# A change to a kernel

A Trainium2 kernel in raw Bass. Each change is traced through the code before it is run; then its result is given, and at the end why.

## The inputs

From the reference program:

~~~python
D_MODEL = 1024
BATCH = 1
SEQ = 256
DEPTH = 2
MEM_LEN = 256
RNN_WIDTH = D_MODEL
RNN_BLOCKS = 4
RNN_BLOCK = RNN_WIDTH // RNN_BLOCKS
CONV_WIDTH = 4
LRU_C = 8.0
HEAD_DIM = 64
N_Q_HEADS = D_MODEL // HEAD_DIM
N_KV_HEADS = 2
GROUP = N_Q_HEADS // N_KV_HEADS
ATTN_WIDTH = N_Q_HEADS * HEAD_DIM
KV_WIDTH = N_KV_HEADS * HEAD_DIM
WINDOW = 128
BLOCK = 128
ROPE_THETA = 500000.0
ROT_DIM = HEAD_DIM // 4
IN_COLS = 2 * RNN_WIDTH + ATTN_WIDTH + 2 * KV_WIDTH + 2 * D_MODEL
CROSS_HEADS = 4
CROSS_HEAD_DIM = D_MODEL // CROSS_HEADS
CROSS_WIDTH = CROSS_HEADS * CROSS_HEAD_DIM
D_FF = -(-8 * D_MODEL // (3 * 256)) * 256
LN_EPS = 1e-5
DEEPNORM_ALPHA = (2 * DEPTH) ** 0.25
DEEPNORM_BETA = (8 * DEPTH) ** -0.25
NEG_INF = -1e30
DEPTH_2 = 1
GRID_W = 64
CTX_LEN = 256
MIX_W = D_MODEL
NA_HEADS = 8
NA_HEAD_DIM = 64
NA_W = NA_HEADS * NA_HEAD_DIM
NA_KH = 8
NA_KW = 16
SGU_GROUPS = 8
SGU_W = MIX_W - NA_W
SGU_GROUP_DIM = SGU_W // SGU_GROUPS
SGU_CHUNK = 128
N_GROUPS = 4
def setup_inputs(seed=0):
    out = dict(first_inputs(seed))
    for name, value in second_inputs(seed + 1).items():
        if name != "x":
            out[name + "_2"] = value
    return out
def setup_inputs(seed=0):
    import zlib
    import numpy as np
    out = dict(_drawn_inputs(seed))
    spreads = {}
    factors = {'conv_b': 6.834,
     'b_rg': 42.13,
     'b_ig': 28.933,
     'sinks': 8.0,
     'q_gain_2': 8.0,
     'k_gain_2': 8.0,
     'rpb_2': 8.0,
     'sgu_ln_2': 200.0,
     'sgu_b_2': 200.0,
     'out_gain_2': 70.4,
     'rg_b_2': 200.0,
     're_b_2': 200.0,
     'rg_w_2': 5.676,
     're_w_2': 6.408,
     'w1_2': 4.788,
     'w3_2': 4.336,
     'w2_2': 4.396}
    for name, (base, spread) in spreads.items():
        noise = np.random.default_rng([zlib.crc32(name.encode()), seed]).standard_normal(out[name].shape)
        drawn = base * np.exp(spread * noise) if base else spread * noise
        out[name] = __import__('jax').numpy.asarray(drawn.astype(out[name].dtype))
    for name, factor in factors.items():
        out[name] = (out[name] * factor).astype(out[name].dtype)
    return out
~~~

## The kernel

This version passes the check below. Parts that the changes do not touch are left out, as marked.

~~~python
from contextlib import ExitStack
import numpy as np
import concourse.bass as bass
from concourse import mybir
F = mybir.dt.float32
R = mybir.dt.float32r
ALU = mybir.AluOpType
ACT = mybir.ActivationFunctionType
AX = mybir.AxisListType
S = 256
D = 1024
DEPTH = 2
ALPHA = float((2 * DEPTH) ** 0.25)
LN_EPS = 1e-5
EPS = 1e-6
DFF = 2816
# ... lines 17 to 32 stand in the diff
                plan.append((a, e, r, 512, ((j * 256, 256), (a2, j * 256, 256))))
        def down(c):
            e, j = (l, c) if split is None else (c // split, c % split)
            plan.append((b, e, j * 256, 256, ((0, 1024),)))
        for c in range(n):
# ... lines 38 to 51 stand in the diff
        plan.append(("w_in", l, 0, 1024, ((3072, 256),)))
        plan.append(("w_rg", l, 0, 1024, ((0, 256),)))
        plan.append(("w_ig", l, 0, 1024, ((0, 256),)))
        for c in range(4):
            wide("w_in", l, 3328 + c * 512)
        for c in range(2):
            wide("w_br_rnn", l, c * 512)
        for c in range(4):
            wide("ckv_w", l, c * 512)
        for c in range(2):
# ... lines 62 to 82 stand in the diff
class Queue:
    def __init__(self, sem):
        self.sem, self.n, self.items, self.seen = sem, 0, [], {}
    def wait(self, tokens):
        for t in tokens:
            if t is None:
                continue
            if isinstance(t, list):
                self.wait(t)
                continue
            sem, value = t
            if self.seen.get(id(sem), 0) < value:
                self.seen[id(sem)] = value
                self.items.append(lambda e, sem=sem, value=value: e.wait_ge(sem, value))
    def put(self, fn, waits, inc=True):
        self.wait(waits)
        if inc:
            self.n += 1
            sem = self.sem
            self.items.append(lambda e: fn(e).then_inc(sem, 1))
            return (sem, self.n)
        self.items.append(fn)
        return None
    def last(self):
        return (self.sem, self.n)
def build(nc, ins, outs):
    ctx = ExitStack()
    with ctx:
        def sb(name, shape, dt=F):
            return ctx.enter_context(nc.sbuf_tensor(name, shape, dt))
        def sem(name):
            return ctx.enter_context(nc.semaphore(name))
        raw = sb("raw", [128, RAW, 2048])
        whs = sb("whs", [128, SPL, 2048], R)
        wls = sb("wls", [128, SPL, 2048], R)
        h = sb("h", [128, 2, D])
        P0 = [sb(f"P0{k}", [128, 8, S], R) for k in "hl"]
        P1 = [sb(f"P1{k}", [128, 8, S], R) for k in "hl"]
        memT = sb("memT", [128, 8, S])
        arena = sb("arena", [128, 6144])
        lnb = sb("lnb", [128, 2, D])
        ident = sb("ident", [128, 128])
        smask = sb("smask", [128, 256])
        rope = sb("rope", [128, 2, 2, 8])
        vec = sb("vec", [128, 2 * NVEC + 66])
        sink = sb("sink", [128, DEPTH, 16])
        sp8 = sb("sp8", [128, 2, 16])
        sm = sb("sm", [128, 704])
        mhalf = sb("mhalf", [128, 8])
        rw = sb("rw", [128, 8, 20])
        rwh = sb("rwh", [128, 8, 20], R)
# ... lines 134 to 140 stand in the diff
        tail = tail_room.enter_context(nc.sbuf_tensor("tail", [128, 16896 - 6144], F))
        banks = [ctx.enter_context(nc.psum_tensor(f"bank{i}", [128, 512], F)) for i in range(8)]
        PE, AC, VE, GP = (Queue(sem(n)) for n in ("s_pe", "s_act", "s_dve", "s_pool"))
        SP = Queue(None)
        s_raw = [sem(f"s_raw{i}") for i in range(RAW)]
        s_out = sem("s_out")
        def arr(off, *shape):
            n = 1
            for x in shape:
                n *= x
            v = tail[:, off - 6144:off - 6144 + n] if off >= 6144 else arena[:, off:off + n]
            if len(shape) == 2:
                v = v.rearrange("p (a b) -> p a b", a=shape[0])
            if len(shape) == 3:
                v = v.rearrange("p (a b c) -> p a b c", a=shape[0], b=shape[1])
            return v
        def mm(out, lhsT, rhs, start, stop, *w, inc=False, skip=False):
            return PE.put(lambda e: e.matmul(out, lhsT, rhs, start=start, stop=stop, skip_group_check=skip), w, inc)
        def tr(out, in_, *w, inc=False):
            n = in_.shape[0]
            return PE.put(lambda e: e.transpose(out, in_, ident[0:n, 0:n]), w, inc)
        def act(out, in_, func, *w, bias=0.0, scale=1.0, acc=None):
            if acc is None:
                return AC.put(lambda e: e.activation(out, in_, func, bias=bias, scale=scale), w)
            return AC.put(lambda e: e.activation(out, in_, func, bias=bias, scale=scale, accum_out=acc), w)
        def tt(out, a, b, op, *w):
            return VE.put(lambda e: e.tensor_tensor(out, a, b, op), w)
        def ts(out, a, s1, s2, op0, op1, *w):
            if s2 is None:
                return VE.put(lambda e: e.tensor_scalar(out, a, s1, None, op0), w)
            return VE.put(lambda e: e.tensor_scalar(out, a, s1, s2, op0, op1), w)
        def stt(out, a, s, b, op0, op1, *w):
            return VE.put(lambda e: e.scalar_tensor_tensor(out, a, s, b, op0, op1), w)
        def red(out, a, op, *w):
            return VE.put(lambda e: e.tensor_reduce(out, a, AX.X, op), w)
        def vcopy(out, a, *w):
            return VE.put(lambda e: e.tensor_copy(out, a), w)
# ... lines 178 to 186 left out
        def load(dst, src, *w, s=None):
            q = sem(s)
            SP.wait(w)
            SP.items.append(lambda e: e.dma_start(dst, src).then_inc(q, 16))
            return (q, 16)
        def rows_of(ap, n, off=0):
            return bass.AP(ap.tensor, off, [[0, 128], [1, n]])
# ... lines 194 to 197 left out
        def mm3(out, x, w, start, stop, *waits, inc=False, skip=False):
            mm(out, x[0], w[0], start, False, *waits, skip=skip)
            mm(out, x[0], w[1], False, False, skip=skip)
            return mm(out, x[1], w[0], False, stop, inc=inc, skip=skip)
        def split(pair, src, *w, free=None, mul=None):
# ... lines 203 to 209 left out
        plan = stream_plan()
        NU = len(plan)
# ... lines 212 to 219 left out
        raw_free = [None] * NU
        spl_free = [None] * len(order)
        split_tok = {}
        state = {"start": None, "half": 0, "slow": False, "dma": 0, "split": 0, "take": 0, "pace": 1, "n": 0}
        def here(n):
            return (s_raw[n % RAW], 16 * (n // RAW + 1))
        def emit_dma():
            while state["dma"] < NU:
                n = state["dma"]
                if n >= RAW and raw_free[n - RAW] is None:
                    return
                state["dma"] += 1
                SP.wait([raw_free[n - RAW] if n >= RAW else None])
                SP.items.append(lambda e, n=n: e.dma_start(raw[:, n % RAW, :], ins["ws"][n])
                                .then_inc(s_raw[n % RAW], 16))
        def split_half():
            i = state["split"]
# ... lines 237 to 242 stand in the diff
                if used[j] is not None and free is None:
                    return False
# ... lines 245 to 251 stand in the diff
            if f:
                state["split"] += 1
                split_tok[n] = [split_tok[n], tok]
                raw_free[n] = tok
                emit_dma()
            else:
                split_tok[n] = tok
            return True
        def pump():
            while split_half():
                pass
        def feed(k):
# ... lines 264 to 269 stand in the diff
            if n not in split_no:
                return n, raw[:, n % RAW, :].rearrange("p (k c) -> p k c", k=k), here(n)
            while state["split"] <= split_no[n]:
                assert split_half()
            return n, [x.rearrange("p (k c) -> p k c", k=k) for x in slots[slot_of[n][0]]], split_tok[n]
        def release(n, tok):
            if n in split_no:
                spl_free[split_no[n]] = tok
                if not state["slow"]:
                    pump()
            else:
                raw_free[n] = tok
                emit_dma()
        side = []
        def tick():
            state["n"] += 1
            if state["n"] % state["pace"] == 0 and side and next(side[0], "end") == "end":
                side.pop(0)
            if state["slow"]:
                feed(1)
        def finish_side():
            while side:
                if next(side[0], "end") == "end":
                    side.pop(0)
        bankfree = [[] for _ in range(8)]
        c_ident = load(ident[:, :], ins["ident"], s="d_ident")
        c_cond = load(sm[:, 640:656], ins["cond"], s="d_cond")
        xr = ins["x"].rearrange("a (t p) d -> p (a t) d", p=128)
        c_h = [load(h[:, t, :], xr[:, t, :], s=f"d_h{t}") for t in range(2)]
        SP.items.append(lambda e: e.dma_start(raw[:, 0, :], ins["ws"][0]).then_inc(s_raw[0], 16))
        state["dma"] = 1
        emit_dma()
        c_vec = load(vec[:, :], ins["vecs"], s="d_vec")
        ctm = lnb[:, :, :]
        c_mem = load(ctm, ins["mem"].rearrange("a (t p) d -> p (a t) d", p=128), s="d_mem")
        c_mask = load(smask[:, :], ins["smask"], s="d_mask")
        c_rope = load(rope[:, :, :, :], ins["rope"], s="d_rope")
        c_sink = load(sink[:, :, :].rearrange("p a b -> p (a b)"), rows_of(ins["sinks"], 32), s="d_sink")
# ... lines 308 to 313 stand in the diff
        fm_tmp = [None, None]
        def to_fm(src, t, ks, dst, *w, free=None, scale=None, shift=None, mul=None, tb=(7, 6), tmp=None):
            tok = []
            for g in range(0, len(ks), 4):
                i = (g // 4) % 2
                b = tb[(g // 4) % len(tb)]
                bank = banks[b]
                for j in range(4):
                    k = ks[g + j]
                    p = tr(bank[:, j * 128:(j + 1) * 128], src[:, k * 128:(k + 1) * 128],
                           c_ident, list(w), bankfree[b], inc=(j == 3))
                ps = bank[:, :].rearrange("p (a b) -> p a b", a=4)
                k = ks[g]
                ix = (slice(None), slice(k, k + 4), slice(t * 128, (t + 1) * 128))
                if not isinstance(dst, list):
                    v = copy_by(g // 4, dst[ix], ps, p, free)
# ... lines 330 to 333 left out
                else:
                    q = tmp[:, i * 512:(i + 1) * 512].rearrange("p (a b) -> p a b", a=4)
                    for j in range(4):
                        s_, b_ = scale[:, k + j:k + j + 1], (0.0 if shift is None else shift[:, k + j:k + j + 1])
# ... lines 338 to 346 left out
        def gemm_tm(name, srcs, bank_of, evac, cols=512, by_src=False):
            per = 2048 // cols
            units = [take(name, per) for _ in range(8 // per)]
            last = len(units) - 1
            for ui, i in ([(u, i) for i in range(len(srcs)) for u in range(last + 1)] if by_src else
                          [(u, i) for u in range(last + 1) for i in range(len(srcs))]):
                n, w, tok = units[ui]
# ... lines 354 to 366 left out
        def gemm_fm(name, x, ready, bank2, evac):
            units = [take(name, 4) for _ in range(2)]
            for ui, (n, w, tok) in enumerate(units):
                for ct in range(4):
                    b = bank2[ct // 2]
                    out = banks[b][:, (ct % 2) * 256:(ct % 2) * 256 + 256]
                    for kk in range(4):
                        k = ui * 4 + kk
                        m = mm3(out, part(w, slice(None), kk, slice(ct * 128, (ct + 1) * 128)),
                                part(x, slice(None), k), k == 0 and ct % 2 == 0, k == 7,
                                tok, ready, bankfree[b] if k == 0 else None, skip=True,
                                inc=(kk == 3 and ct % 2 == 1))
# ... lines 379 to 386 left out
        L = {"lnb": None, "P1": None, "h": [[c_h[0]], [c_h[1]]]}
# ... lines 388 to 405 left out
        def normalise(l, which, rs, gb, out, free, fm=True):
# ... lines 407 to 409 left out
            for t in range(2 if fm else 0):
                tok, turned[t] = to_fm(h[:, t, :], t, range(8), P0, rs[t], free=free, scale=vec[:, vo:vo + 8],
                                       shift=vec[:, vo + 8:vo + 16], tmp=arr(A_Q, 1024))
                out["t"].append(tok)
                yield
            for t in range(2):
                x = h[:, t, :]
                v = tt(x, x, lnb[:, 0, :], ALU.mult, rs[t], gb, turned[t])
                v = tt(x, x, lnb[:, 1, :], ALU.add, v)
                L["h"][t] = [v]
                L["lnb"] = v
                yield
# ... lines 422 to 464 stand in the diff
        V_CW, V_CB, V_RG, V_IG, V_LAM = 0, 32, 40, 48, 56
        def softplus_setup():
            lam = [vec[:, l * NVEC + V_LAM:l * NVEC + V_LAM + 8] for l in range(2)]
            y, z, z2, p, q = (smv(100 + 16 * i, 16) for i in range(5))
            for l in range(2):
                s_ = slice(8 * l, 8 * l + 8)
                a = act(y[:, s_], lam[l], ACT.Abs, c_vec)
                m = ts(q[:, s_], lam[l], -1.0, 0.0, ALU.mult, ALU.max, c_vec)
            a = act(y, y, ACT.Exp, a, scale=-1.0)
            v = ts(z, y, 2.0, None, ALU.add, None, a)
# ... lines 475 to 477 left out
            v = ts(p, z2, 1.0 / 19, 1.0 / 17, ALU.mult, ALU.add, v)
# ... lines 479 to 486 left out
        def mem_setup():
            M = {}
            toks = []
            for t in range(2):
                tok, p = to_fm(ctm[:, t, :], t, range(8), memT, c_mem, tb=(5, 4))
# ... lines 492 to 494 left out
        def mixer(l, ready, phase):
# ... lines 496 to 499 left out
            C = {}
# ... lines 501 to 541 left out
            def rotate():
                k3 = qkv[:, :, 0:1152].rearrange("p t (n d) -> p t n d", d=64)
                for t in range(2):
                    x1, x2 = k3[:, t, :, 0:8], k3[:, t, :, 8:16]
                    c, s_ = (bcast_mid(rope[:, t, i, :], 18) for i in range(2))
# ... lines 547 to 549 left out
                    a2 = tt(tmp[2], x2, c, ALU.mult, C.get("rot"))
                    b2 = tt(tmp[3], x1, s_, ALU.mult, C.get("rot"))
                    a = tt(x1, tmp[0], tmp[1], ALU.subtract, a, b, b2)
                    C["rot"] = tt(x2, tmp[2], tmp[3], ALU.add, a2, b2)
            def gates(name, dst, vb, key):
                n, w, tok = take(name, 8)
                for b4 in range(4):
# ... lines 557 to 561 left out
                    for ct in range(2):
                        f = 2 * b4 + ct
                        s_ = act(dst[:, f, :], banks[b][:, ct * 256:ct * 256 + 256], ACT.Sigmoid, m, phase,
# ... lines 565 to 572 left out
            def recurrence():
                for f in range(8):
                    a1 = act(tn[:, f, :], ra[:, f, :], ACT.Tanh, C["r"], phase, c_sp,
                             scale=sp8[:, 0, 8 * l + f:8 * l + f + 1])
                    a2 = act(ra[:, f, :], ra[:, f, :], ACT.Exp, a1, scale=sp8[:, 1, 8 * l + f:8 * l + f + 1])
                    if f % 2:
                        s_ = slice(f - 1, f + 1)
# ... lines 580 to 614 left out
            def attention():
# ... lines 616 to 643 left out
                def scores(i):
# ... lines 645 to 653 left out
                    s_ = Sb[i % 3].rearrange("p (a b) -> p a b", a=nh)
# ... lines 655 to 662 left out
                    for j in range(nh):
                        a = act(s_[:, j, :], s_[:, j, :], ACT.Exp, v, bias=nm[:, o + 2 * j:o + 2 * j + 1],
                                acc=den[:, o + 2 * j:o + 2 * j + 1])
                    exp_tok[i] = a
                def turn(i):
                    s_ = Sb[i % 3]
                    for j in range(4):
                        m = tr(banks[7][:, j * 128:(j + 1) * 128], s_[:, j * 128:(j + 1) * 128], exp_tok[i],
                               bankfree[7], inc=(j == 3))
                    sfree[i % 3] = m
                    a = copy_by(i, PTb[i % 2], banks[7][:, :].rearrange("p (a b) -> p a b", a=4), m,
                                ptfree[i % 2], e0)
                    bankfree[7] = [a]
                    pt_tok[i] = a
# ... lines 677 to 763 left out
            L["P1"] = PE.last()
            src = [(P0, t, mfm[t]) for t in range(2)]
            gemm_tm("w_out", src, lambda i: i, res_evac(rs, 0))
            gemm_tm("w_out", src, lambda i: 2 + i, res_evac(rs, 1), by_src=True)
            return C, gb, rs
        def cross(l, C, gb, rs):
            kT, v_tm = arr(6144, 8, 256), arr(8192, 2, D)
            qT, Pb = arr(0, 8, 256), arr(2048, 8, 256)
# ... lines 772 to 780 stand in the diff
                    f = c * 4 + j * 2
                    X[("q", f // 2)] = copy_by(j, qT[:, f:f + 2, :], ps, m, mend)
                    return [X[("q", f // 2)]]
                return evac
            for c in range(2):
                gemm_fm("cq_w", P0, N["t"], (2 * c, 2 * c + 1), q_evac(c))
            den, mx, nm = smv(256, 8), smv(264, 8), smv(272, 8)
            def attend():
                pt = {}
                ptfree = [None, None]
                def scores(t, hp):
                    b = 6 + t
                    for j in range(2):
                        hd = 2 * hp + j
                        for k in range(2):
                            m = mm(banks[b][:, j * 256:(j + 1) * 256], qT[:, 2 * hd + k, t * 128:(t + 1) * 128],
                                   kT[:, 2 * hd + k, :], k == 0, k == 1, C["k"], X[("q", hd)], bankfree[b],
                                   inc=(j == 1 and k == 1))
                    ps = banks[b][:, :].rearrange("p (a b) -> p a b", a=2)
# ... lines 800 to 809 left out
                def turn(hd):
                    b = 4 + hd % 2
                    for t in range(2):
                        for k in range(2):
                            m = tr(banks[b][:, (2 * k + t) * 128:(2 * k + t + 1) * 128],
                                   Pb[:, 4 * t + hd, k * 128:(k + 1) * 128], X[(t, hd // 2)], bankfree[b],
                                   inc=(t == 1 and k == 1))
                    a = copy_by(hd, PTb[hd % 2], banks[b][:, :].rearrange("p (a b) -> p a b", a=4), m,
                                ptfree[hd % 2], mend)
                    bankfree[b] = [a]
                    pt[hd] = a
                def weigh(hd):
# ... lines 822 to 829 left out
                    ps = banks[b][:, :].rearrange("p (a b) -> p a b", a=2)
# ... lines 831 to 838 left out
                turn(0)
                turn(1)
                yield
                for hd in range(2, 6):
                    weigh(hd - 2)
                    if hd < 4:
                        turn(hd)
                    if hd % 2:
                        yield
# ... lines 848 to 854 stand in the diff
            oT = [[X[("o", hd)] for hd in range(2)], [X[("o", hd)] for hd in range(2, 4)]]
            src = [(P1, t, oT) for t in range(2)]
            gemm_tm("co_w", src, lambda i: i, res_evac(rs, 0))
# ... lines 858 to 865 stand in the diff
            hb = arr(0, 4, 256)
            sb_ = arr(1024, 4, 256)
            start = now()
            done = {}
            def turn_hidden(c):
                p = c % 2
                for t in range(2):
                    for k in range(2):
                        m = tr(banks[7][:, (2 * k + t) * 128:(2 * k + t + 1) * 128],
                               hb[:, (2 * c + t) % 4, k * 128:(k + 1) * 128], done[("hid", c, t)], bankfree[7],
                               inc=(t == 1 and k == 1))
                done[("tr", c)] = m
                a = split(part(P1, slice(None), slice(2 * p, 2 * p + 2)),
                          banks[7][:, :].rearrange("p (a b) -> p a b", a=2), m, free=[start, done.get(("B", c - 2))])
                bankfree[7] = [a]
                done[("hT", c)] = a
            def up_chunk(c):
                units = [take(up, 4) for _ in range(2)]
                for ui, t in ((0, 0), (0, 1), (1, 0), (1, 1)):
                    b = 4 + (2 * c + t) % 3
                    n, w, tok = units[ui]
# ... lines 887 to 910 left out
            def down_chunk(c):
# ... lines 912 to 914 left out
                n, w, tok = take(down, 2)
# ... lines 916 to 942 left out
        Q = {"sq": None}
# ... lines 944 to 953 left out
        for l in range(DEPTH):
            C, gb, rs = mixer(l, hT, now())
            if l == DEPTH - 1:
                c_ctx = load(ctxr, ins["ctx"].rearrange("a (t p) d -> p (a t) d", p=128), C["attn_end"], s="d_ctx")
            tok = cross(l, C, gb, rs)
            if l == DEPTH - 1:
                Q["ph"] = now()
                def ctx_rows():
                    for t in range(2):
                        cn.append(rms_rows(2 + t, ctxr[:, t, :], D, ctxr[:, t, :], c_ctx))
# ... lines 964 to 966 left out
            done = mlp(NFC, "ffn_wi", "ffn_wo", tok, None)
            rs = {}
            for t in range(2):
                for n in range(2):
                    bankfree[2 * n + t] = ln_half(rs, t, n, banks[2 * n + t], done[("acc", t, n)])
            N = {}
# ... lines 973 to 996 stand in the diff
                    free=[L["P1"], v2, v1], tb=(7, 6), tmp=arr(A_Q, 1024))[0]
        kT, vt, qT = arr(6144, 4, 512), arr(8192, 4, 512), arr(5120, 4, 256)
        sqb = arr(4096, 512)
        nrm = [arr(512 * i, 512) for i in range(4)]
        ona = memT[:, 0:4, :].rearrange("p a b -> p (a b)").rearrange("p (t d) -> p t d", t=2)
        ub, vb = arr(A_Q, 2, 512), arr(A_Q + 1024, 2, 512)
        Z = {}
        def rms_heads(i, bank, m, dst, gain, kcol):
            ps = bank[:, :].rearrange("p (a b) -> p a b", a=8)
            a = act(sqb, bank[:, :], ACT.Square, m, ph, Z.get("sq"))
            s8, r8 = smv(216 + 8 * (i % 2), 8), smv(232 + 8 * (i % 2), 8)
            v = red(s8, sqb.rearrange("p (a b) -> p a b", a=8), ALU.add, a)
            Z["sq"] = v
            v = ts(s8, s8, 1.0 / 64, EPS, ALU.mult, ALU.add, v)
            g = gtt(r8, s8, mhalf[:, 0:8], ALU.pow, v)
            nb = nrm[i]
            v = tt(nb.rearrange("p (a b) -> p a b", a=8), ps, bcast(r8, 64), ALU.mult, g, Z.get(("n", i)), ph)
            def turn():
                yield
                b = 6 + i % 2
                for j in range(4):
                    t_ = tr(banks[b][:, j * 128:(j + 1) * 128], nb[:, j * 128:(j + 1) * 128], v, bankfree[b], inc=(j == 3))
                Z[("n", i)] = t_
                e_ = ts(dst[:, :, kcol:kcol + 128], banks[b][:, :].rearrange("p (a b) -> p a b", a=4), gain, None,
                        ALU.mult, None, t_, ph)
                bankfree[b] = [e_]
                Z["qk"] = e_
# ... lines 1024 to 1047 stand in the diff
                               free=[v1] + ph, tb=(5, 4), tmp=arr(A_Q, 1024))[0]
                yield
        side.append(x_fm())
        xsrc = [(P0, t, xT[t]) for t in range(2)]
        both = [(P1, t, cT[t]) for t in range(2)] + xsrc
        kcol = (256, 384, 0, 128)
        def v2_evac(i, bank, m):
# ... lines 1055 to 1061 stand in the diff
            def evac(i, bank, m):
                Z[key if key == "u" else (key, i)] = act(dst[:, i, :], bank[:, :],
                                                         ACT.Gelu_apprx_tanh if key == "u" else ACT.Copy, m, ph)
                return [AC.last()]
            return evac
        gemm_tm("w_in_2", xsrc, lambda i: i, gelu_evac(ub, "u"))
        finish_side()
        ph2 = now()
        Sb = [arr(512 * i, 512) for i in range(3)]
        PTb = [arr(1536 + 512 * i, 4, 128) for i in range(2)]
        mx2, nm2, dn2 = smv(256, 16), smv(272, 16), smv(288, 16)
        y2 = arr(2560, 2, D)
        sq = arr(A_Q + 2048, 512)
        ws = memT[:, 4:8, :].rearrange("p a b -> p (a b)").rearrange("p (a b) -> p a b", a=8)
        c_ws = load(ws, ins["sgu_w"], ph2, s="d_ws")
        lnw = arr(4608, 512)
        c_lnw = load(lnw, rows_of(ins["sgu_ln"], 512), ph2, s="d_lnw")
        Q["ph"] = ph2
        def attention2():
# ... lines 1081 to 1083 left out
            def scores(i):
# ... lines 1085 to 1089 left out
                s_ = Sb[i % 3]
# ... lines 1091 to 1097 left out
            def turn(i):
                for j in range(4):
                    m = tr(banks[7][:, j * 128:(j + 1) * 128], Sb[i % 3][:, j * 128:(j + 1) * 128], ex[i], bankfree[7],
                           inc=(j == 3))
                sfree[i % 3] = m
                a = act(PTb[i % 2], banks[7][:, :].rearrange("p (a b) -> p a b", a=4), ACT.Copy, m, ptfree[i % 2], ph2)
                bankfree[7] = [a]
                pt[i] = a
# ... lines 1106 to 1149 left out
        for t in range(2):
            Z["vs", t] = act(vb[:, t, :], vb[:, t, :], ACT.Gelu_apprx_tanh, Z["vs", t])
        for t in range(2):
            g_ = gating(t)
            next(g_)
            side.append(g_)
        finish_side()
        yt = [to_fm(y2[:, t, :], t, range(8), P0, Z[("na", 0)], Z[("na", 1)], Z[("sg", t)], scale=ogain, free=xfree,
                    tmp=arr(A_GATE, 1024))[0] for t in range(2)]
        ysrc = [(P0, t, yt[t]) for t in range(2)]
        Q["ph"] = now()
        xs = arr(2560, 2, D)
        sq = arr(5120, D)
        xn_ = {}
        mo = [arr(512 * i, 512) for i in range(4)]
        def merge_evac(c):
# ... lines 1166 to 1172 stand in the diff
                return [v]
            return evac
        for c in range(2):
            state["slow"] = c == 1
            if c == 0:
                cst = arr(2048, 384)
                c_cst = load(cst, ins["cst"], Q["ph"], s="d_cst")
            gemm_tm("w_out_2", ysrc, lambda i, c=c: 2 * c + i, merge_evac(c), by_src=c == 1)
        yfree = PE.last()
        fT = []
        for t in range(2):
            fT.append(to_fm(xs[:, t, :], t, range(8), P0, xn_[t], scale=cols[:, 40:48], shift=cols[:, 32:40],
                            free=[yfree, v3], tmp=arr(A_GATE, 1024))[0])
# ... lines 1186 to 1189 left out
        rows = [p[:, :, :].rearrange("p a b -> p (a b)").rearrange("p (t d) -> p t d", t=2) for p in P1]
        rfree = now()
        for i in range(8):
            p, t, g = i // 4, (i // 2) % 2, i % 2
            b = (6, 7, 5)[i % 3]
            for j in range(4):
                k = 4 * g + j
                m_ = tr(banks[b][:, j * 128:(j + 1) * 128], f32(P0[p][:, k, t * 128:(t + 1) * 128]), fT[t], bankfree[b],
                        inc=(j == 3))
# ... lines 1199 to 1207 left out
        bankfree[4] = [v]
# ... lines 1209 to 1230 left out
        v = stt(w4, o1, -2.0, e4, ALU.mult, ALU.add, v)
        v = first_max(o2, w4, v)
        v = tt(o1, o1, o2, ALU.add, v)
        def spread(dst, e_, v):
            p0 = list(e_.ap[0])
            a = bass.AP(e_.tensor, e_.offset, [p0, [4, 2], [0, 4], [1, 4]])
            b = bass.AP(oh.tensor, oh.offset, [p0, [4, 2], [1, 4], [0, 4]])
            return tt(dst.rearrange("p (t g e) -> p t g e", t=2, g=4), a, b, ALU.mult, v)
        mask, slot, cmax, gs = smv(336, 32), smv(368, 32), smv(552, 1), smv(304, 16)
        vm = spread(mask, o1, v)
        v = tt(o1, o1, e4, ALU.mult, vm)
        v = red(s1, o1, ALU.add, v)
        v = recip(s2, s1, v)
        v = tt(s2, s2, ptop, ALU.mult, v)
# ... lines 1245 to 1253 stand in the diff
                m = mm(banks[4][:, 16 * dst:16 * dst + 16], a, mask[:, 16 * t:16 * t + 16], j == 0, j == len(pairs) - 1,
                       vm, c_cst, bankfree[4], inc=(j == len(pairs) - 1))
        v = stt(slot, banks[4][:, 0:32], 1.0, mask, ALU.add, ALU.mult, m)
        v1_ = red(cmax, banks[4][:, 32:48], ALU.max, m)
        bankfree[4] = [v, v1_]
        cnt, ends, begins, place = smv(96, 16), smv(112, 16), smv(128, 16), smv(144, 32)
        first, second = smv(176, 2), smv(178, 2)
        c_ = vcopy(cnt, banks[4][:, 32:48], m)
        bankfree[4] = [v, v1_, c_]
        d_ = VE.put(lambda e: e.tensor_tensor_scan(ends, ones[:, 0:16], cnt, 0.0, ALU.mult, ALU.add), [c_, c_cst])
        d_ = tt(begins, ends, cnt, ALU.subtract, d_)
        v_off = vcopy(offi[:, :], begins, d_)
        v_flag = ts(flag[:, :], cmax, 128.0, None, ALU.is_le, None, v1_)
# ... lines 1267 to 1271 left out
        v_place = tt(second, second, first, ALU.subtract, a_, d_)
        v_slot = ts(slot, slot, -1.0, None, ALU.add, None, v, v_place)
        def finish(done):
            fo = [arr(4096 + 512 * i, 512) for i in range(4)]
            for t in range(2):
# ... lines 1277 to 1283 stand in the diff
                                .then_inc(s_out, 16))
            SP.items.append(lambda e: e.wait_ge(s_out, 32))
        tail_room.close()
        Pm = sb("Pm", [128, 2, 128], R)
        Pall = sb("Pall", [128, 2, 512], R)
        Y = [[sb(f"Y{i}{k}", [128, 1024], R) for k in "hl"] for i in range(2)]
        more = [sb(f"more{i}", [128, 2048], R) for i in range(2)]
        start = now()
        state["start"] = start
        slots += [(more[0][:, :], more[1][:, :])]
        used += [None]
        def sparse():
            hb, sb_ = arr(0, 2, 256), arr(1024, 2, 256)
            T, done = {}, {}
            xall = [arr(2432, 5, 640), memT[:, :, :].rearrange("p a b -> p (a b)")[:, 0:1920].rearrange("p (a b) -> p a b", a=3)]
            count = arr(5632, 512)
            parts = ((0, 0, 5), (1, 5, 8))
            def g_(*key):
                return T.get(key)
# ... lines 1303 to 1341 left out
            def turn_onehot(e):
                for t in range(2):
                    tr(banks[6][:, t * 128:(t + 1) * 128], f32(Pm[:, t, :]), T["P", e], bankfree[6])
                for t in range(2):
                    m = mm(banks[6][:, 256:257], f32(Pm[:, t, :]), gate[:, 16 * t + e:16 * t + e + 1], t == 0, t == 1,
                           v_gate, inc=(t == 1))
# ... lines 1348 to 1384 left out
            def down(e, c):
                n, w, tok = take("w2_2", 2)
# ... lines 1387 to 1399 left out
            def scatter(e):
                for hf in range(2):
                    for t in range(2):
                        b = 2 * hf + t
                        for p in range(2):
                            m = mm(banks[b][:, :], back(e % 2)[:, t, :], Y[e % 2][p][:, hf * 512:(hf + 1) * 512],
                                   e == 0 and p == 0, e == NEXP - 1 and p == 1, T["y", e, hf], T["B", e],
                                   bankfree[b] if e == 0 else None, inc=(p == 1))
                        done[("acc", t, hf)] = m
                T["sc", e] = m
# ... lines 1410 to 1414 left out
            onehot(1)
            state["slow"] = True
            feed(2)
            for e in range(NEXP):
                up(e, 0)
# ... lines 1420 to 1427 stand in the diff
                    pick(e + 1)
# ... lines 1429 to 1434 stand in the diff
                        onehot(e + 2)
                feed(2)
            scatter(NEXP - 1)
            finish(done)
        def dense():
            finish(mlp(2 * NEXP, "w1_2", "w2_2", fT, lambda c, t: gate[:, 16 * t + c // 2:16 * t + c // 2 + 1],
                       paired=True))
        engines = (SP, AC, VE, PE)
        for q in engines:
            q.wait([v_flag])
        saved = [(q.n, dict(q.seen), q.items) for q in engines]
        kept = (dict(state), list(raw_free), list(spl_free), dict(split_tok), [list(b) for b in bankfree],
                list(used), dict(slot_of))
# ... lines 1448 to 1489 left out
def _layout(x):
    f32 = np.float32
    w = {k: np.asarray(v) for k, v in x.items()}
    plan = stream_plan()
# ... lines 1494 to 1497 left out
    for i, (name, l, r, rows, runs) in enumerate(plan):
# ... lines 1499 to 1504 left out
    cols = []
# ... lines 1506 to 1543 left out
def kernel(**inputs):
# ... lines 1545 to 1548 left out
    arrays, ins = {}, {}
# ... lines 1550 to 1552 left out
        ins[name] = nc.dram_tensor(f"in_{name}_dram", a.shape, _mybir.dt.from_np(a.dtype), kind="ExternalInput").ap()
# ... lines 1554 to 1557 left out
~~~

## The check

Each version is built for the chip and then run in the instruction-level simulator with its race detector on. The run must end, and the outputs must be finite and agree with the reference within bounds. A version can fail by a data race, a semaphore race, a deadlock, NaN or inf, wrong values, a read of memory that it has not written, or a refusal by the build. The simulator fills memory that was never written with NaN and refuses most reads of bytes that still belong to an earlier tile.

## Change 1, to the kernel above

~~~diff
--- before.py
+++ after.py
@@ -17,16 +17,16 @@
 NFC = DFF // 256
 NEXP = 16
 NEG = -1e30
-ADA = ((0, 1, 2, 3), (6, 7, 8, 9))
+ADA = ((0, 1, 2, 3), (4, 5, 6, 7, 8, 9, 10, 11))
 RAW = 3
 SPL = 3
-WHOLE = ("w_ada_2", "w_rg", "w_ig")
+WHOLE = ("w_rg", "w_ig")
 def stream_plan():
     plan = []
     def wide(name, l, col, rows=1024):
         for r in range(0, rows, 512):
             plan.append((name, l, r, 512, ((col, 512),)))
-    def mlp(a, a2, b, l, n, split):
+    def mlp(a, a2, b, l, n, split, beside=()):
         def up(c):
             e, j = (l, c) if split is None else (c // split, c % split)
             for r in (0, 512):
@@ -38,14 +38,14 @@
             up(c)
             if split is None and c:
                 down(c - 1)
+                per = -(-2 * len(beside) // 8)
+                for i in range(per * (c - 1), min(per * c, 2 * len(beside))):
+                    plan.append(("w_ada_2", 0, 512 * (i % 2), 512, ((512 * beside[i // 2], 512),)))
             if split and c % 2:
                 down(c - 1)
                 down(c)
         if split is None:
             down(n - 1)
-    def ada(*chunks):
-        for c in chunks:
-            wide("w_ada_2", 0, c * 512)
     for l in range(DEPTH):
         for c in range(6):
             wide("w_in", l, c * 512)
@@ -62,21 +62,15 @@
             wide("w_br_attn", l, c * 512)
         for c in range(2):
             wide("w_out", l, c * 512)
-        ada(ADA[l][0])
         for c in range(2):
             wide("cq_w", l, c * 512)
-        ada(ADA[l][1])
         for c in range(2):
             wide("co_w", l, c * 512)
-        ada(ADA[l][2])
-        mlp("ffn_wi", "ffn_wi+", "ffn_wo", l, NFC, None)
-        ada(ADA[l][3])
-    ada(4, 5)
+        mlp("ffn_wi", "ffn_wi+", "ffn_wo", l, NFC, None, ADA[l])
     for c in (1, 2, 0, 3, 4):
         wide("w_in_2", 0, c * 512)
     for c in range(2):
         wide("w_out_2", 0, c * 512)
-    ada(10, 11)
     mlp("w1_2", "w3_2", "w2_2", 0, 2 * NEXP, 2)
     return plan
 NVEC = 112
@@ -134,7 +128,7 @@
         rwl = sb("rwl", [128, 8, 20], R)
         pos = sb("pos", [128, 2, 4])
         sel = sb("sel", [2, 128])
-        row = sb("row", [2, 512])
+        allone = sb("allone", [128, 128])
         flag = sb("flag", [128, 1], mybir.dt.int32)
         offi = sb("offi", [128, 16], mybir.dt.int32)
         tail_room = ctx.enter_context(ExitStack())
@@ -237,6 +231,15 @@
             if i >= len(order) or order[i] >= state["dma"]:
                 return False
             n = order[i]
+            f = state["half"]
+            if plan[n][0] == "w_ada_2":
+                tok = modulate_half(n, f)
+                state["half"] = 1 - f
+                if f:
+                    state["split"] += 1
+                    raw_free[n] = tok
+                    emit_dma()
+                return True
             if n not in slot_of:
                 j = used.index(min(used, key=lambda x: -1 if x is None else x))
                 free = state["start"] if used[j] is None else spl_free[used[j]]
@@ -245,7 +248,6 @@
                 used[j] = i
                 slot_of[n] = (j, free)
             j, free = slot_of[n]
-            f = state["half"]
             c = slice(f * 1024, (f + 1) * 1024)
             tok = split([x[:, c] for x in slots[j]], raw[:, n % RAW, c], here(n), free=free)
             state["half"] = 1 - f
@@ -264,6 +266,8 @@
             for _ in range(k):
                 split_half()
         def take(name, k):
+            while plan[state["take"]][0] == "w_ada_2":
+                state["take"] += 1
             n = state["take"]
             assert plan[n][0] == name, (plan[n], name)
             state["take"] += 1
@@ -308,6 +312,7 @@
         c_sel = load(sel[:, :], ins["sel"], s="d_sel")
         c_pos = load(pos[:, :, :].rearrange("p a b -> p (a b)"), ins["pos"], s="d_pos")
         c_rw = load(rw[:, :, :], ins["rw"], s="d_rw")
+        c_one = GP.put(lambda e: e.memset(allone[:, :], 1.0), [])
         c_mh = GP.put(lambda e: e.memset(mhalf[:, :], -0.5), [])
         def copy_by(i, out, in_, *w):
             return act(out, in_, ACT.Copy, *w) if i % 2 == 0 else vcopy(out, in_, *w)
@@ -422,43 +427,52 @@
         cs = smv(640, 16)
         c_cs = act(cs, cs, ACT.Silu, c_cond)
         cols = smv(560, 64)
-        A = {"row": None, "turn": []}
+        A = {}
         V2 = 2 * NVEC
         b_ada, ogain, qg, kg, sgb = (vec[:, V2 + a:V2 + b] for a, b in
                                      ((0, 48), (48, 56), (56, 57), (57, 58), (58, 66)))
-        def turn_row():
-            while A["turn"]:
-                A["turn"].pop()()
-        def ada_row(b=4):
-            turn_row()
-            for ui in range(2):
-                n, w, tok = take("w_ada_2", 4)
-                for kk in range(4):
-                    k = 4 * ui + kk
-                    m = mm(banks[b][0:2, :], cs[:, 2 * k:2 * k + 2], w[:, kk, :], k == 0, k == 7, tok, c_cs,
-                           bankfree[b] if k == 0 else None, inc=(kk == 3))
-                release(n, m)
-                tick()
-            a = act(row[:, :], banks[b][0:2, :], ACT.Copy, m, A["row"])
-            bankfree[b] = [a]
-            return a
-        def ada_cols(c, b=4, b2=5):
-            a = ada_row(b)
-            pump()
-            def turn():
-                for j in range(4):
-                    m = tr(banks[b2][:, 2 * j:2 * j + 2], row[:, j * 128:(j + 1) * 128], a, c_ident, bankfree[b2],
-                           inc=(j == 3))
-                A["row"] = m
-                ps = banks[b2][:, 0:8].rearrange("p (a b) -> p a b", a=4)
-                o = 4 * c if c < 4 else 32 + 4 * (c - 6)
-                bb = b_ada[:, 4 * c:4 * c + 4]
-                v = tt(cols[:, o:o + 4], ps[:, :, 0], bb, ALU.add, m, c_vec)
-                if c < 4:
-                    v = tt(cols[:, 16 + o:20 + o], ps[:, :, 1], bb, ALU.add, m)
-                bankfree[b2] = [v]
-                A[c] = v
-            A["turn"].append(turn)
+        A_SUM = 10240
+        def sums(l, c, j=0):
+            i = c - ADA[l][0] if l else 4 * j + c
+            return arr(A_SUM + 512 * i, 512)
+        def modulate_start(l, free):
+            z = GP.put(lambda e: e.memset(arr(A_SUM, 4096), 0.0), [free])
+            at = tail[0:1, A_SUM - 6144:A_SUM - 6144 + 4096]
+            if l:
+                A["start", l] = [load(at, ins["b_ada"][0:1, 2048:6144], z, s="d_ba1")]
+            else:
+                A["start", l] = [load(at[:, 2048 * j:2048 * j + 2048], ins["b_ada"][0:1, 0:2048], z, s=f"d_ba0{j}")
+                                 for j in range(2)]
+        def modulate_half(n, f):
+            c, r = plan[n][4][0][0] // 512, plan[n][2]
+            l = c >= 4
+            for kk in (2 * f, 2 * f + 1):
+                k = r // 128 + kk
+                w = raw[:, n % RAW, kk * 512:(kk + 1) * 512]
+                for j in range(1 if l else 2):
+                    o = sums(l, c, j)
+                    A["sum", c, j] = stt(o, w, cs[:, 2 * k + j:2 * k + j + 1], o, ALU.mult, ALU.add, here(n), c_cs,
+                                         A["start", l], A.get(("sum", c, j)))
+            return [A["sum", c, j] for j in range(1 if l else 2)]
+        def modulate_cols(l, b):
+            pairs = [(c, 0) for c in (6, 7, 8, 9)] if l else [(c, j) for j in range(2) for c in range(4)]
+            for i, (c, j) in enumerate(pairs):
+                for q in range(4):
+                    m = mm(banks[b][:, 4 * i + q:4 * i + q + 1], sums(l, c, j)[:, q * 128:(q + 1) * 128], allone[:, 0:1],
+                           True, True, A["sum", c, j], c_one, bankfree[b], inc=(q == 3))
+            if l:
+                v = vcopy(cols[:, 32:48], banks[b][:, 0:16], m)
+            else:
+                v = vcopy(cols[:, 0:32], banks[b][:, 0:32], m)
+            bankfree[b] = [v]
+            A["cols", l] = v
+        def modulate_rows(dst, *w):
+            for i, c in enumerate((4, 5, 10, 11)):
+                b = (4, 5, 0, 2)[i]
+                m = mm(banks[b][:, :], allone[:, :], sums(1, c), True, True, A["sum", c, 0], c_one, bankfree[b], inc=True)
+                a = act(dst[:, i // 2, (i % 2) * 512:(i % 2) * 512 + 512], banks[b][:, :], ACT.Copy, m, list(w))
+                bankfree[b] = [a]
+                A["rows", i // 2] = a
         A_XC, A_RA, A_I, A_T, A_G = 0, 2048, 4096, 6144, 8192
         A_GATE = 10240
         A_Q = 14336
@@ -772,9 +786,8 @@
             PTb = [arr(4096 + 512 * i, 4, 128) for i in range(2)]
             X, N = {}, {}
             mend = C["attn_end"]
+            modulate_start(l, [PE.last(), mend])
             side.append(normalise(l, 1, rs, gb, N, PE.last()))
-            tick()
-            ada_cols(ADA[l][0])
             finish_side()
             def q_evac(c):
                 def evac(j, ps, m):
@@ -848,7 +861,6 @@
             at = attend()
             next(at)
             side.append(at)
-            ada_cols(ADA[l][1], 0, 1)
             finish_side()
             gb = load_ln(l, 2)
             rs = {}
@@ -858,8 +870,6 @@
             gemm_tm("co_w", src, lambda i: 2 + i, res_evac(rs, 1), by_src=True)
             L["P1"] = PE.last()
             side.append(normalise(l, 2, rs, gb, N, PE.last()))
-            tick()
-            ada_cols(ADA[l][2])
             finish_side()
             return N["t"]
         def mlp(nch, up, down, ready, gate, paired=False):
@@ -973,24 +983,22 @@
             side.append(normalise(l, 3, rs, gb, N, PE.last(), fm=l < DEPTH - 1))
             if l < DEPTH - 1:
                 tick()
-            ada_cols(ADA[l][3])
+            modulate_cols(l, 4)
             finish_side()
             hT = N["t"]
-        turn_row()
+        gab = lnb
+        modulate_rows(gab, L["lnb"])
         ph = now()
         bias = arr(A_GATE, 2, 8, 256)
         c_bias = load(bias, ins["bias"], ph, s="d_bias")
-        gab = lnb
-        c_gab = [load(gab[:, i, :], rows_of(ins["b_ada"], D, o), L["lnb"], s=f"d_gab{i}")
-                 for i, o in enumerate((2048, 5120))]
         rb = smv(400, 20)
         c_rb = [load(smv(400, 4), rows_of(ins["rg_b"], 4), ph, s="d_rb0"),
                 load(smv(404, 16), rows_of(ins["re_b"], 16), ph, s="d_rb1")]
         xs = arr(2048, 2, D)
         Q["ph"] = ph
-        v1 = ts(cols[:, 8:16], cols[:, 8:16], 1.0, None, ALU.add, None, [A[c] for c in range(4)])
+        v1 = ts(cols[:, 8:16], cols[:, 8:16], 1.0, None, ALU.add, None, A["cols", 0])
         v2 = ts(cols[:, 24:32], cols[:, 24:32], 1.0, None, ALU.add, None, v1)
-        v3 = ts(cols[:, 40:48], cols[:, 40:48], 1.0, None, ALU.add, None, [A[c] for c in range(6, 10)])
+        v3 = ts(cols[:, 40:48], cols[:, 40:48], 1.0, None, ALU.add, None, A["cols", 1])
         xn = [rms_rows(t, h[:, t, :], D, xs[:, t, :], L["h"][t]) for t in range(2)]
         def ctx_fm(t):
             return to_fm(ctxr[:, t, :], t, range(8), P1, cn[t], scale=cols[:, 24:32], shift=cols[:, 16:24],
@@ -1024,24 +1032,9 @@
                 yield
             side.append(turn())
             return [v]
-        B_ADA = ((3, 2), (0, 1))
-        def ada_wide(i, o):
-            a = ada_row(B_ADA[i][0])
-            if i == 0:
-                pump()
-            def spread_row():
-                b = B_ADA[i][1]
-                m = mm(banks[b][:, :], sel[:, :], row[:, :], True, True, a, c_sel, bankfree[b], inc=True)
-                A["row"] = m
-                g_ = gab[:, i, o * 512:(o + 1) * 512]
-                v = tt(g_, g_, banks[b][:, :], ALU.add, m, c_gab)
-                bankfree[b] = [v]
-                Z[("g", i)] = v
-            A["turn"].append(spread_row)
         cT, xT = [], [[], []]
         for o in range(2):
             cT.append(ctx_fm(o))
-            ada_wide(0, o)
         def x_fm():
             for t in range(2):
                 xT[t] += to_fm(xs[:, t, :], t, range(8), P0, xn[t], scale=cols[:, 8:16], shift=cols[:, 0:8],
@@ -1055,7 +1048,6 @@
             Z["v"] = copy_by(i, vt[:, (i + 2) % 4, :], bank[:, :], m, ph, Z.get("v"))
             return [Z["v"]]
         gemm_tm("w_in_2", both, lambda i: i, lambda i, bank, m: rms_heads(i, bank, m, kT, kg, kcol[i]))
-        turn_row()
         gemm_tm("w_in_2", both, lambda i: (4, 5, 0, 1)[i], v2_evac)
         gemm_tm("w_in_2", xsrc, lambda i: 2 + i, lambda i, bank, m: rms_heads(i, bank, m, qT, qg, i * 128))
         def gelu_evac(dst, key):
@@ -1166,7 +1158,7 @@
             def evac(t, bank, m):
                 s_ = slice(c * 512, (c + 1) * 512)
                 o = mo[2 * c + t]
-                v = tt(o, bank[:, :], gab[:, 0, s_], ALU.mult, m, Z[("g", 0)], Q["ph"])
+                v = tt(o, bank[:, :], gab[:, 0, s_], ALU.mult, m, A["rows", 0], Q["ph"])
                 Z[("x", t, c)] = tt(h[:, t, s_], h[:, t, s_], o, ALU.add, v)
                 if c:
                     xn_[t] = rms_rows(t, h[:, t, :], D, xs[:, t, :], Z[("x", t, 0)], Z[("x", t, 1)])
@@ -1245,9 +1237,6 @@
         v = tt(o1, o1, bcast(s2, 4), ALU.mult, v)
         v_gate = spread(gate, o1, v)
         state["slow"] = False
-        for o in range(2):
-            ada_wide(1, o)
-        turn_row()
         tri, ones, iota = cst[:, 0:128], cst[:, 128:256], cst[:, 256:384]
         for dst, pairs in ((0, ((tri, 0),)), (1, ((ones, 0), (tri, 1))), (2, ((ones, 0), (ones, 1)))):
             for j, (a, t) in enumerate(pairs):
@@ -1277,7 +1266,7 @@
                 for n in range(2):
                     s_ = slice(n * 512, (n + 1) * 512)
                     o = fo[2 * n + t]
-                    v = tt(o, banks[2 * n + t][:, :], gab[:, 1, s_], ALU.mult, done[("acc", t, n)], Z[("g", 1)])
+                    v = tt(o, banks[2 * n + t][:, :], gab[:, 1, s_], ALU.mult, done[("acc", t, n)], A["rows", 1])
                     v = tt(h[:, t, s_], h[:, t, s_], o, ALU.add, v)
                 SP.wait([v])
                 SP.items.append(lambda e, t=t: e.dma_start(outs[0][0, t * 128:(t + 1) * 128, :], h[:, t, :])
@@ -1420,8 +1409,6 @@
                 up(e, 1)
                 feed(1)
                 down(e, 0)
-                if e:
-                    scatter(e - 1)
                 turn_hidden(e, 1)
                 feed(1)
                 if e + 1 < NEXP:
@@ -1429,6 +1416,8 @@
                 feed(1)
                 down(e, 1)
                 feed(1)
+                if e:
+                    scatter(e - 1)
                 if e + 1 < NEXP:
                     turn_onehot(e + 1)
                     if e + 2 < NEXP:
~~~

### Trace

1. The diff in order.
   - `ADA` and `WHOLE`: w_ada_2 leaves WHOLE. Its units move from between the gemms into the two layer mlps, beside the chunks.
   - `row` [2,512] goes; `allone` [128,128] arrives.
   - `split_half` gets an ada branch, and `take` skips ada units.
   - GP memsets `allone`.
   - `turn_row/ada_row/ada_cols` become `modulate_*`, with sums at tail offset 10240..14336.
   - `cross` loses its ada calls and two ticks and gains `modulate_start`.
   - After each mlp there is `modulate_cols(l, 4)`; after the layers, `modulate_rows` on banks 4, 5, 0, 2 into lnb.
   - v1, v3, merge and finish wait on new tokens; `ada_wide` is gone.
   - `scatter(e-1)` moves behind `down(e, 1)`.

2. Plan counts. Layer 0 has 4 chunks, 8 units, `per = -(-8//8) = 1`: c=1 puts unit 0, c=8 puts unit 7. Layer 1 has 8 chunks, 16 units, per 2: c=1 puts 0,1 and c=8 puts 14,15. At c=9 and 10 the range is empty. So every ada unit precedes up(9). Taking a unit of up(9) runs `while state["split"] <= split_no[n]`, which passes through all of them before `modulate_cols`. The builder of `split_no` is unprinted; ada units lie in `order` if that is built from WHOLE.

3. Can the assert on `split_half()` fail at an ada unit? The branch needs no split slot, sets `raw_free[n]` at the second half and calls `emit_dma`. With RAW=3 the next DMA is therefore emitted. `used` and `spl_free` are not touched for that index, so slot choice by `min(used)` never meets an ada index.

4. Arithmetic of a half. Unit rows r=512, f=1: kk=2,3, k=4+kk=6,7, `w = raw[:, slot, kk*512:...]`. The old view was `(k c)` with k=4 and lhsT `cs[:, 2k:2k+2]`, so column 2k+j is the same condition value. The stt is w*cs+o in place on fp32 SBUF; both tensors and the scalar start at partition 0. Repeated writes to o carry `A.get(("sum", c, j))`, so the same-engine read waits on its producer. `l = c >= 4` is a bool, but True hashes as 1, hence `A["start", l]` is found.

5. Does a raw slot get reused too early? `raw_free[n]` is a list of the last sum tokens; `Queue.wait` accepts lists. VE counts in order (the Trainium skill calls that queue strict FIFO), so the last tokens cover the first half too.

6. Is `A["start", l]` present when a pump reaches ada? `modulate_start` runs at the start of cross, while cq_w (4 units), co_w (4) and the first ups and down lie ahead. Split slots number 3, so no pump passes those before they are taken. The key exists.

7. Who else holds tail 10240..14336? A_GATE is the same offset. In cross, kT is 6144..8192, v_tm 8192..10240, `to_fm` scratch A_Q 14336..15360; mlp's printed buffers are 0..2048. The memset waits `[PE.last(), mend]`. PE.last() there is the w_out matmul, which reads P0 made from the merged gates, so gate reads come earlier through `mfm`; the merge itself is unprinted. The bias DMA waits z, and the stt waits that DMA, ordering memset, load, add.
   Could ctxr lie there, loaded just before? Its definition is unprinted, but `bias` (10240..14336) was already loaded at ph before `ctx_fm` reads ctxr, so a ctxr there would have been destroyed in the passing code.

8. Reuse of the sums. After layer 0 the mixer writes A_GATE under `phase = now()`, taken after `modulate_cols(0)`. Layer 1's memset waits a later PE count. `c_bias` waits ph, taken after `modulate_rows`. If `now()` includes PE, as its uses as a phase token imply, the PE reads are done.

9. `modulate_cols`. l=0: i=4j+c, output column 16j+4c+q; sums index 4j+c. The old code put condition 0 at 4c and condition 1 at 16+4c. These agree. l=1: c=6..9 gives index c-4 and column 32+4(c-6), as before. Bias sits once, on partition 0, in each sum; the ones vector adds over partitions, so it counts once. Each [128,1] matmul is start and stop, so a later clear of has_written harms nothing already finished. Only q==3 increments, and the skill gives matmuls program-order completion, so the last m covers 32 columns. Bank 4 waits `bankfree[4]`; normalise uses 7 and 6.

10. `modulate_rows`. Chunks 4,5 are columns 2048..3072 and 10,11 are 5120..6144, the offsets the old `c_gab` used. `allone` as lhsT broadcasts the sum to 128 partitions. Banks 0 and 2 wait their `ln_half` tokens. The ACT write of lnb waits `L["lnb"]`, the final VE reader. `A["rows", 0]` is overwritten by the second copy's token, which also covers the first since ACT counts in order.

11. Operand shape: `ins["b_ada"][0:1, 2048:6144]` needs a 2-D tensor, where the old use was `rows_of`, shape-blind. The line setting its shape is left out. It is an open point, with nothing printed against it.

12. Removed waits. v1 formerly waited A[0..3] and now `A["cols", 0]`, which writes all 32 columns in one copy; v3 likewise with cols 32:48. Removing `ada_row`, `ada_cols` and `ada_wide` removes the only printed users of `row`. `c_sel` is merely unwaited. SBUF shrinks: 2048 bytes out, 512 in.

13. Scatter move. e=1: up, down(1,0), turn_hidden, pick(2), down(1,1), scatter(0), turn_onehot(2). Does down(1,1) overwrite Y[0]? Its parity is Y[1]. Does anything replace back(0) before scatter(0)? By parity expert 2's transposed matrix goes there, and `turn_onehot(2)` still follows. Middle, e=8: Y[0] was last read by scatter(6), emitted in trip 7. Last, e=15: scatter(14), then the final scatter(15). Accumulation stays in banks 0..3 in order e=0..15. pick's body is unprinted; nothing printed lets it touch Y or back.

14. Deadlock: every new wait names an instruction already emitted, SP's wait on z included, whose own waits, `[PE.last(), mend]`, are earlier counts. No cycle can form across queues filled in this order.

15. Weighing: no fault follows from the printed lines. The riskiest new access is the sum area over A_GATE, closed by `modulate_start(l, [PE.last(), mend])` and the later phase tokens. The unseen b_ada shape and the moved scatter's hidden neighbours keep some doubt. The forecast is a pass.

Verdict before the run: it passes the check (chance of passing: 79 in 100).

### Result

The version failed with a semaphore race.

~~~text
SemaphoreRace: The program ends on core 0 but no engine of the core is ordered after these semaphore increments. Wait for each on core 0 before the program ends (a plain Pool drain also waits for Pool's own DMAs):
  semaphore $117 d_sel: SP (I-64) (incremented it to 16)
~~~

## Trying a fix

The message names one increment: SP's DMA for `c_sel` raises `d_sel`, semaphore $117, to 16, and no engine of core 0 is ordered after it before the program ends. `load` gives this DMA its own semaphore, and here no other load's wait covers it. The only printed wait on `c_sel` was the matmul in `ada_wide`. The change deleted `ada_wide` and left the load. Step 12 saw this and called it harmless. A repair can supply a wait or drop the DMA. Since `allone` now spreads the rows, nothing printed reads `sel`, and a wait would only keep a dead copy; the load and its buffer go. The new loads `d_ba00`, `d_ba01` and `d_ba1` need no such repair: `modulate_half` waits for them through `A["start", l]`.

~~~diff
--- before.py
+++ after.py
@@ -128,5 +128,4 @@
         rwl = sb("rwl", [128, 8, 20], R)
         pos = sb("pos", [128, 2, 4])
-        sel = sb("sel", [2, 128])
         allone = sb("allone", [128, 128])
         flag = sb("flag", [128, 1], mybir.dt.int32)
@@ -310,5 +309,4 @@
         c_rope = load(rope[:, :, :, :], ins["rope"], s="d_rope")
         c_sink = load(sink[:, :, :].rearrange("p a b -> p (a b)"), rows_of(ins["sinks"], 32), s="d_sink")
-        c_sel = load(sel[:, :], ins["sel"], s="d_sel")
         c_pos = load(pos[:, :, :].rearrange("p a b -> p (a b)"), ins["pos"], s="d_pos")
         c_rw = load(rw[:, :, :], ins["rw"], s="d_rw")
~~~

With the load gone, `d_sel` is neither created nor incremented, so the reported race cannot recur. One semaphore and 512 bytes per partition are freed. A left-out reader of `sel` would now fail by name, but it would likely have waited on `c_sel` and prevented this message. The input `sel` stays declared without a reader, which the build likely accepts. A value fault could still show if outputs were not yet compared. A pass is likely. Chance of passing: 88 in 100.

The patched version passed the check.

The pass confirms that the unobserved increment was the only fault the check found, and that no left-out line needs `sel` or its load. The patch cures the fault, adds no wait and gives up no part of the change. The two deletions were run together, so the run does not show that the buffer had to go. Whether `_layout` still builds the `sel` input is unprinted. The patched version was not run on a chip.

## Why change 1 failed

The rule comes from the message: a DMA's semaphore increment, as here, must have some engine ordered after it before the program ends, even when nothing reads the data that it announces.

Before the change, the vector add in `spread_row` waited for the matmul's token, and that matmul waited for `c_sel`. The load was thus observed as a side effect of its use. Deleting the use removed that order, and here no other load's wait replaced it.

On a chip (not run) the outputs would likely be unharmed: `sel` has its own buffer and no printed reader, and the load is issued near the start. The Trainium skill's DMA page asks that a DMA semaphore be 0 at first use; whether an increment unobserved at program end does harm stays unsettled here.

The trace in hindsight. Step 12 went wrong. It came to the exact place and wrote "`c_sel` is merely unwaited", taking an unwaited load to be harmless. The check lists "a semaphore race" among its failures, and step 12 did not test the orphaned increment against it. The printed code was enough to raise the doubt: the `c_sel` line stands as context, and the final SP wait covers only `s_out`. That no left-out line held another wait for `c_sel` is shown by the message.

Step 14 looked only at new waits for cycles and asked nothing about increments that had lost theirs. Step 15's "no fault follows from the printed lines" therefore fell with step 12. The open points of steps 11 and 13, the `b_ada` shape and the moved `scatter`, were not the fault: the patched version keeps both and passes.

To carry over. When a change deletes the last wait that covers a DMA's semaphore increment, check that the increment goes too or that some engine is still ordered after it before the program ends.
